# A change to a kernel

A Trainium2 kernel in raw Bass. Each change is traced through the code before it is run; then its result is given, and at the end why.

## The inputs

From the reference program:

~~~python
D_MODEL = 1024
BATCH = 1
SEQ = 256
DEPTH = 2
EPS = 1e-6
ROPE_THETA = 10000.0
D_FF = 2816
CONV_K = 4
BLOCK = 128
D_MIX = 2 * D_MODEL
SSD_WIDTH = D_MIX // 2
SSD_HEAD_DIM = 64
SSD_HEADS = SSD_WIDTH // SSD_HEAD_DIM
SSD_GROUPS = 2
SSD_STATE = 128
SSD_CONV_DIM = SSD_WIDTH + 2 * SSD_GROUPS * SSD_STATE
SSD_CHUNK = 128
ML_WIDTH = D_MIX - SSD_WIDTH
ML_HEADS = 4
ML_V_DIM = ML_WIDTH // ML_HEADS
ML_QK_DIM = ML_V_DIM // 2
ML_CHUNK = 128
HY_SPLITS = (SSD_WIDTH, SSD_CONV_DIM, SSD_HEADS, ML_HEADS * ML_QK_DIM, ML_HEADS * ML_QK_DIM,
             ML_WIDTH, ML_WIDTH, ML_HEADS, ML_HEADS)
HY_IN = sum(HY_SPLITS)
ATT_HEAD_DIM = 64
ATT_HEADS = D_MODEL // ATT_HEAD_DIM
IDX_HEADS = ATT_HEADS // 2
IDX_DIM = ATT_HEAD_DIM
TOPK_MAX = 256
SA_SPLITS = (ATT_HEADS * ATT_HEAD_DIM, ATT_HEAD_DIM, ATT_HEAD_DIM, IDX_HEADS * IDX_DIM, IDX_DIM, IDX_HEADS)
SA_IN = sum(SA_SPLITS)
N_EVEN = (DEPTH + 1) // 2
N_ODD = DEPTH // 2
GRID_W = 64
NA_HEADS = 8
NA_HEAD_DIM = 64
def setup_inputs(seed=0):
    out = dict(first_inputs(seed))
    for name, value in second_inputs(seed + 1).items():
        if name != "x":
            out[name + "_2"] = value
    return out
def setup_inputs(seed=0):
    import zlib
    import numpy as np
    out = dict(_drawn_inputs(seed))
    spreads = {}
    factors = {'hy_conv_b': 2.89,
     'hy_d_skip': 3.611,
     'hy_igate_bias': 64.0,
     'hy_mlstm_norm': 3.438,
     'sa_q_norm': 8.0,
     'sa_k_norm': 8.0,
     'na_q_norm_2': 8.0,
     'na_k_norm_2': 8.0,
     'na_rpb_2': 5.971,
     'gla_gf_up_2': 2.669,
     'gla_gf_bias_2': 22.546,
     'gla_gb_bias_2': 43.04,
     'gla_out_norm_2': 3.886,
     'mla_cq_norm_2': 8.0,
     'mla_ckv_norm_2': 8.0,
     'mla_q_norm_2': 8.0,
     'mla_k_norm_2': 8.0,
     'ffn2_norm_2': 2.696,
     'gla_gb_up_2': 8.0}
    for name, (base, spread) in spreads.items():
        noise = np.random.default_rng([zlib.crc32(name.encode()), seed]).standard_normal(out[name].shape)
        drawn = base * np.exp(spread * noise) if base else spread * noise
        out[name] = __import__('jax').numpy.asarray(drawn.astype(out[name].dtype))
    for name, factor in factors.items():
        out[name] = (out[name] * factor).astype(out[name].dtype)
    return out
~~~

## The kernel

This version passes the check below. Parts that the changes do not touch are left out, as marked.

~~~python
from contextlib import ExitStack
import concourse.bass as bass
import numpy as np
from concourse import mybir
F32 = mybir.dt.float32
F32R = mybir.dt.float32r
BF16 = mybir.dt.bfloat16
I32 = mybir.dt.int32
ALU = mybir.AluOpType
ACT = mybir.ActivationFunctionType
AX = mybir.AxisListType
P = 128
S = 256
TT = S // P
D = 1024
KD = D // P
# ... lines 17 to 19 left out
NEG = -1e30
TAKEN_KEY = -3e38
SLOTS = 4
# ... lines 23 to 25 left out
COLS = 256
CHUNKS = FF // COLS
# ... lines 28 to 38 left out
HY_Q = HY_DT + SSD_H
HY_K = HY_Q + 512
HY_V = HY_K + 512
HY_O = HY_V + 1024
HY_IG = HY_O + 1024
HY_FG = HY_IG + ML_H
SA_H, SA_IH, SA_D = 16, 8, 64
# ... lines 46 to 52 stand in the diff
NA_H = 8
RPB_R, RPB_C = 2 * WIN_R - 1, 2 * WIN_C - 1
GLA_H, GLA_DK, GLA_DV, GLA_C = 4, 64, 128, 64
MLA_H, MLA_NOPE, MLA_R, MLA_DV = 4, 128, 64, 128
MLA_QK = MLA_NOPE + MLA_R
Z_NQ, Z_NK, Z_NV = 0, 512, 1024
Z_GQ, Z_GK, Z_GV, Z_GR, Z_GL = 1536, 1792, 2048, 2560, 3072
# ... lines 60 to 62 left out
Z_W = [min(COLS, Z_IN - i * COLS) for i in Z_TILES]
# ... lines 64 to 66 left out
R_SAQ, R_SAK, R_NAQ, R_NAK = 0, 64, 128, 192
R_GB, R_MQ, R_MK = 256, 768, 960
N_ROW = 1152
C_ID, C_CAUS_T, C_INV = 0, 128, 256
N_EARLY = 288
C_CAUS, C_WIN, C_LE, C_GT, C_GE, C_LT = 288, 800, 864, 992, 1120, 1248
C_COS, C_SIN, C_REV = 1376, 1440, 1504
N_CONST = 1632
FFN_PIECES = [SLOT] * (3 * CHUNKS)
MIXER_PIECES = [[SLOT] * (6 + 4 + 12 + 8), [KD * w for w in SA_W] + [SLOT] * 4]
MIXER_PIECES += [[KD * w for w in Z_W] + [SLOT] * (4 + 2 + 4 + 2) + [2 * MLA_H * MLA_QK, SLOT] + [SLOT] * (4 + 2 + 4)] * 2
STAGES = 3 * len(MIXER_PIECES)
PIECES = [n for m in MIXER_PIECES for n in FFN_PIECES + m + FFN_PIECES]
def constants():
# ... lines 81 to 83 left out
    c[:, C_CAUS_T:C_CAUS_T + P] = np.where(i <= j, 0, NEG)
# ... lines 85 to 92 left out
    for at, m in ((C_LE, i <= j), (C_GT, i > j), (C_GE, i >= j), (C_LT, i < j)):
# ... lines 94 to 102 left out
class Tally:
    def __init__(self):
        self.at = {}
    def __call__(self, sem, n=1):
        self.at[sem.name] = self.at.get(sem.name, 0) + n
        return self.at[sem.name]
class Banks:
    def __init__(self):
        self.next, self.uses, self.filled = 0, [0] * 4, [0] * 4
    def take(self, by_piece=False):
        b = self.next
        self.next = (b + 1) % 4
        self.uses[b] += 1
        self.filled[b] += not by_piece
        return b
class Thread:
    def __init__(self, e, step):
        self.e, self.step = e, step
        self.see, self.banks, self.piece = Tally(), Banks(), 0
    def link(self, ins):
        ins.then_inc(self.step, 1)
        self.e.wait_ge(self.step, self.see(self.step))
    def done(self, ins, sem):
        ins.then_inc(sem, 1)
        self.e.wait_ge(sem, self.see(sem))
def two_blocks(nc, A, out):
    with ExitStack() as ctx:
        def sb(name, shape, dt=F32, where=ctx):
            return where.enter_context(nc.sbuf_tensor(name, shape, dt))
        def sem(name):
            return ctx.enter_context(nc.semaphore(name))
        xT = sb("xT", [P, KD, S])
        hT = sb("hT", [P, 2, KD, S], F32R)
# ... lines 136 to 161 left out
        rope1 = sb("rope1", [P, 2, TT, 32])
        squares = sb("squares", [P, 2048])
# ... lines 164 to 176 left out
        with ExitStack() as m:
            later_const = sb("later_const", [P, N_CONST - N_EARLY], where=m)
            rows = sb("rows", [P, N_ROW], where=m)
            gate_up = sb("gate_up", [16, 2, 256], where=m)
        ctx.enter_context(nc.sbuf_tensor("later_room", [P, TT * SSD_W + ML_H * S], F32))
        with ExitStack() as m:
# ... lines 183 to 196 left out
            xde = squares[:, 0:1024]
            state = squares[:, 1024:2048].rearrange("p (g n) -> p g n", g=SSD_G)
# ... lines 199 to 205 left out
        with ExitStack() as m:
            soft = sb("soft", [P, 3, TT, S], where=m)
            soft_pT = sb("soft_pT", [P, 2, 512], where=m)
            soft_m = sb("soft_m", [P, 2, 2, TT], where=m)
            soft_r = sb("soft_r", [P, 2, TT], where=m)
            with ExitStack() as g:
                sa = sb("sa", [P, TT, SA_IN], where=g)
                sa_kd = sb("sa_kd", [P, TT, 2, P], where=g)
                sa_qT = sb("sa_qT", [P, 8, S], where=g)
# ... lines 215 to 224 stand in the diff
            brT = gated[:, :, :, :].rearrange("p q a (k s) -> p q (a k) s", s=S)
            with ExitStack() as g:
                na_bias = sb("na_bias", [P, NA_H, TT, S], where=g)
                na_qT = sb("na_qT", [P, 4, S], where=g)
                na_kT = silu_gate[:, :, :].rearrange("p a (k s) -> p (a k) s", s=S)
            with ExitStack() as g:
                ep = sb("ep", [P, 2, 2, S], where=g)
# ... lines 232 to 239 left out
                am = squares[:, 0:512].rearrange("p (d a n) -> p d a n", d=2, a=TT)
                glT = squares[0:16, 512:1024].rearrange("p (d s) -> p d s", d=2)
                a_in = squares[:, 1024:2048].rearrange("p (h a n) -> p h a n", h=GLA_H, a=TT)
# ... lines 243 to 251 left out
            z_rt = squares[:, :].rearrange("p (n a c) -> p n a c", n=4, a=TT)
        acc = ctx.enter_context(nc.psum_tensor("acc", [P, 4, 512], F32))
        bank = ctx.enter_context(nc.psum_tensor("bank", [P, 4, 512], F32))
        raw_in = [sem(f"raw_in{i}") for i in range(SLOTS)]
        hi_ready, lo_ready = sem("hi_ready"), sem("lo_ready")
        flip_hi = sem("flip_hi")
        full = [sem(f"bank_full{i}") for i in range(4)]
# ... lines 259 to 265 stand in the diff
        out_done = sem("out_done")
        setup_v, setup_a = sem("setup_vector"), sem("setup_scalar")
        silu_ready, gate_made, gated_ready = sem("silu_ready"), sem("gate_made"), sem("gated_ready")
        acc_full, acc_taken = sem("acc_full"), sem("acc_taken")
        x_ready, hT_hi, hT_ready = sem("x_ready"), sem("hT_hi"), sem("hT_ready")
        x_squares, sums_ready, sums_full = sem("x_squares"), sem("sums_ready"), sem("sums_full")
        root_col_ready, root_row_full, root_row_ready = sem("root_col_ready"), sem("root_row_full"), sem("root_row_ready")
        gate_scaled = sem("gate_scaled")
        mix_ready = sem("mix_ready")
        x_token = sem("x_token")
        norm_src, squares_ready = sem("norm_src"), sem("squares_ready")
        flip_src = sem("flip_src")
        to_act, to_dve, dve_operand, act_operand = (
            sem("vector_to_scalar"), sem("scalar_to_vector"), sem("vector_operand"), sem("scalar_operand"))
        score_ready, prob_ready, softmax_ready = sem("score_ready"), sem("prob_ready"), sem("softmax_ready")
        x_final = sem("x_final")
        steps = {n: sem(f"{n}_step") for n in ("pe", "act", "dve", "pool", "sp")}
        ident = const[:, C_ID:C_ID + P]
        def late(at, n):
            return later_const[:, at - N_EARLY:at - N_EARLY + n]
        reverse = late(C_REV, P)
        def selector(n, h):
            return const[0:n, C_ID + h:C_ID + h + 1].to_broadcast([n, P])
        def bank_of(b):
            return bank[:, b, :]
        def halves(b, w=COLS):
            return bank[:, b, :].rearrange("p (a c) -> p a c", a=2)[:, :, 0:w]
# ... lines 293 to 298 left out
        def all_taken(t):
            for b in range(4):
                if t.banks.uses[b]:
                    t.e.wait_ge(taken[b], t.banks.uses[b])
        def claim(t, by_piece=False):
            b = t.banks.take(by_piece)
            if t.banks.uses[b] > 1:
                t.e.wait_ge(taken[b], t.banks.uses[b] - 1)
            return b
        def filled(t):
            b = t.banks.take()
            t.e.wait_ge(full[b], t.banks.filled[b])
            return b
        def load(t, src, i=None):
            n = t.piece
            t.piece += 1
            t.e.wait_ge(piece_done, later(n + 1, i, LOOP))
            k = src.shape[1]
            dst = raw[:, n % SLOTS, 0:k * src.shape[2]].rearrange("p (k c) -> p k c", k=k)
            t.e.dma_start(dst, src).then_inc(raw_in[n % SLOTS], 16)
# ... lines 319 to 328 left out
        def split_hi(t, n, i=None):
            if n < len(PIECES):
                size = PIECES[n]
                t.e.wait_ge(raw_in[n % SLOTS], later(16 * (n // SLOTS + 1), i, 16 * LOOP // SLOTS))
                t.e.activation(part_hi[:, n % SLOTS, 0:size], raw[:, n % SLOTS, 0:size], ACT.Copy).then_inc(hi_ready, 1)
        def split_lo(t, n, i=None):
            if n < len(PIECES):
                size = PIECES[n]
                t.e.wait_ge(hi_ready, later(n + 1, i, LOOP))
                t.e.tensor_tensor(part_lo[:, n % SLOTS, 0:size], raw[:, n % SLOTS, 0:size],
                                  part_hi[:, n % SLOTS, 0:size].bitcast(F32), ALU.subtract).then_inc(lo_ready, 1)
        def next_hi(t):
            t.piece += 1
            split_hi(t, t.piece - 1 + LEAD)
        def next_lo(t):
            t.piece += 1
            split_lo(t, t.piece - 1 + LEAD)
        def through(t):
            return SLOTS + t.piece
        def arrived(t, i=None, n=None):
            if n is None:
                n = t.piece
                t.piece += 1
            t.e.wait_ge(lo_ready, later(n + 1, i, LOOP))
            return n % SLOTS
        def slot_cols(s, part, w=COLS):
            return parts[part][:, s, 0:KD * w].rearrange("p (k c) -> p k c", k=KD)
        def slot_rows(s, part, n=D):
            return parts[part][:, s, 0:2 * n].rearrange("p (k c) -> p k c", k=2)
# ... lines 358 to 375 left out
        def ffn_up(t, c, s, which, hT_k=None, between=None):
# ... lines 377 to 387 left out
            mm.then_inc(piece_done, 1)
        def down_tile(pe, rows_hl, moving, d, first, last):
            for g, w in PASSES:
                mm = pe.matmul(acc[:, d // 2, (d % 2) * S:(d % 2 + 1) * S], rows_hl(w)[:, d * P:(d + 1) * P], moving(g),
                               start=(first and d % 2 == 0 and g + w == 0), stop=(last and g == 1),
                               skip_group_check=True)
            return mm
        def ffn_down(pe, c, s, first=False, last=False):
            for d in range(KD):
# ... lines 397 to 399 left out
                if last and d in (1, 3, 5):
                    mm.then_inc(acc_full, 1)
            mm.then_inc(piece_done, 1)
        def ffn_tensor(t, k):
            pe = t.e
            all_taken(t)
            ffn_up(t, 0, arrived(t), 0, hT_waits(t))
# ... lines 407 to 485 left out
        def acc_is_free(t):
            t.e.wait_ge(acc_taken, 4 * t.acc_uses)
            t.e.wait_ge(root_row_ready, t.roots)
            t.acc_uses += 1
        def hT_waits(t):
            n = t.see(hT_ready, KD) - KD
            return lambda k: t.e.wait_ge(hT_ready, n + k + 1)
# ... lines 493 to 538 left out
        def pre_vector(t, at, scale):
            dve = t.e
            def add(b):
# ... lines 542 to 564 left out
        def rms_scalar(t, src, n, d):
            act = t.e
            act.wait_ge(norm_src, t.see(norm_src))
            sq = squares[:, 0:n * d]
            if len(src.shape) == 3:
                sq = sq.rearrange("p (n d) -> p n d", n=n)
            else:
                sq = sq.rearrange("p (a n d) -> p a n d", a=TT, d=d)
            act.activation(sq, src, ACT.Square).then_inc(squares_ready, 1)
            t.see(squares_ready)
# ... lines 575 to 607 left out
        def rms_vector(t, src, n, d, behind_sum=None):
            dve = t.e
            y = mean_root_vector(t, n, d, behind_sum)
            if len(src.shape) == 3:
                yb = y.unsqueeze(2).to_broadcast([P, n, d])
            else:
                yb = y.rearrange("p (a n) -> p a n", a=TT).unsqueeze(3).to_broadcast([P, TT, n // TT, d])
            t.link(dve.tensor_tensor(src, src, yb, ALU.mult))
        def flip_tensor(t, src, n, rows_out=P, order=None):
            pe = t.e
            pe.wait_ge(flip_src, t.see(flip_src))
            for k0 in range(0, n, 2):
                b = claim(t)
                for k in range(k0, min(k0 + 2, n)):
                    for a in range(TT):
                        o = (k - k0) * S + a * P
                        mm = pe.transpose(bank[0:rows_out, b, o:o + P], src(k, a), ident if order is None else order)
                mm.then_inc(full[b], 1)
# ... lines 626 to 644 left out
        def flip_scalar(t, dst, n, scale=None, rows_out=P):
            flip_out(t, dst, n, scale, rows_out, 0)
        def flip_alone_scalar(t, dst, n):
            for k0 in range(0, n, 2):
                m = min(2, n - k0)
                b = filled(t)
                t.e.activation(dst[:, k0:k0 + m, :], bank[:, b, 0:m * S].rearrange("p (k s) -> p k s", s=S), ACT.Copy)\
                    .then_inc(taken[b], 1)
        def flip_alone_vector(t, n):
            t.e.sem_inc(flip_src, 1)
            for k0 in range(0, n, 2):
                t.banks.take()
        def flip_vector(t, dst, n, scale=None, rows_out=P):
            t.e.sem_inc(flip_src, 1)
            flip_out(t, dst, n, scale, rows_out, 1)
        def gain_col(at):
            return lambda k: gain[:, at + k:at + k + 1]
        def split_flip_scalar(t, dst, n, scale=None):
# ... lines 663 to 670 left out
        def split_flip_vector(t, dst, n, scale=None, signal=True):
# ... lines 672 to 684 left out
        def project_tensor(t, widths, feature_major=False, hT_k=None, root=False):
            pe = t.e
            for i, w in enumerate(widths):
# ... lines 688 to 707 left out
                hT_k = None
        def project_scalar(t, dsts, func=ACT.Copy):
            for dst in dsts:
                b = t.banks.take(by_piece=True)
                next_hi(t)
                t.e.wait_ge(piece_done, through(t))
                for a in range(TT):
                    ins = t.e.activation(dst[:, a, :], halves(b, dst.shape[-1])[:, a, :], func,
                                         scale=root_col[:, a:a + 1])
                ins.then_inc(taken[b], 1)
        def project_vector(t, n):
            for _ in range(n):
                t.banks.take(by_piece=True)
                next_lo(t)
# ... lines 722 to 725 left out
        def project_rows_vector(t, dsts, scale=1.0):
# ... lines 727 to 733 left out
        def down_tensor(t, actT, n, hT_k=None):
            pe = t.e
            acc_is_free(t)
            for k0 in range(0, n, 2):
                s = arrived(t)
                for d in range(KD):
                    for k in (k0, k0 + 1):
                        if hT_k and d == 0:
                            hT_k(k)
                        mm = down_tile(pe, lambda w: slot_rows(s, w)[:, k - k0, :], lambda g: actT[:, g, k, :], d, k == 0,
                                       k == n - 1)
                    if k0 == n - 2 and d in (1, 3, 5):
                        mm.then_inc(acc_full, 1)
                mm.then_inc(piece_done, 1)
        def down_scalar(t, n, to_x=False):
            for _ in range(n // 2 - (1 if to_x else 0)):
                next_hi(t)
        def down_vector(t, n):
            for _ in range(n // 2 - 1):
                next_lo(t)
        def rotate(t, lo, hi, cos, sin, heads, tmp):
            dve = t.e
            c = cos.unsqueeze(2).to_broadcast([P, TT, heads, 32])
            s = sin.unsqueeze(2).to_broadcast([P, TT, heads, 32])
            v = [tmp[:, n, :, 0:heads * 32].rearrange("p a (h c) -> p a h c", c=32) for n in range(4)]
            dve.tensor_tensor(v[0], lo, c, ALU.mult)
            dve.tensor_tensor(v[1], hi, s, ALU.mult)
            dve.tensor_tensor(v[2], lo, s, ALU.mult)
            t.link(dve.tensor_tensor(v[3], hi, c, ALU.mult))
            dve.tensor_tensor(lo, v[0], v[1], ALU.subtract)
            t.link(dve.tensor_tensor(hi, v[2], v[3], ALU.add))
        def attend_tensor(t, heads, parts, value, dv, base, order=None, fill=None):
# ... lines 766 to 795 left out
        def attend_scalar(t, heads, dst, fill=None):
            act = t.e
            for i in range(heads + 3):
                if i < heads:
                    t.banks.take()
                    act.wait_ge(score_ready, t.see(score_ready))
                    for a in range(TT):
                        ins = act.activation(soft[:, i % 3, a, :], soft[:, i % 3, a, :], ACT.Exp,
                                             bias=soft_m[:, i % 2, 0, a:a + 1], accum_out=soft_m[:, i % 2, 1, a:a + 1])
                    ins.then_inc(prob_ready, 1)
                if fill:
                    fill(i)
                if 2 <= i <= heads + 1:
                    b = filled(t)
                    act.activation(soft_pT[:, i % 2, :], bank_of(b), ACT.Copy).then_inc(taken[b], 1)
                    act.wait_ge(taken[b], t.banks.uses[b])
                    act.sem_inc(act_operand, 1)
                if i >= 3:
                    b = filled(t)
                    o, r, dv = dst(i - 3)
                    act.activation(o(0), bank[r:r + dv, b, 0:S], ACT.Copy).then_inc(flip_hi, 1)
        def attend_vector(t, heads, scale, bias, dst, fill=None):
# ... lines 818 to 857 left out
        def hybrid_tensor(t):
# ... lines 859 to 861 left out
            hT_k = hT_waits(t)
# ... lines 863 to 1046 left out
        def hybrid_vector(t):
# ... lines 1048 to 1079 left out
            dve.sem_inc(to_act, 1)
# ... lines 1081 to 1113 left out
            dve.sem_inc(to_act, 1)
            project_vector(t, 1)
            dve.wait_ge(to_dve, t.see(to_dve))
            dve.sem_inc(dve_operand, 1)
# ... lines 1118 to 1127 left out
            caus = const[:, C_CAUS_T:C_CAUS_T + P]
# ... lines 1129 to 1134 left out
            for h in range(0, SSD_H, 2):
# ... lines 1136 to 1140 left out
                dve.wait_ge(taken[b], t.banks.uses[b])
                s3 = seg[:, (h // 2) % 2, :].rearrange("p (k n) -> p k n", n=P)
                dve.tensor_tensor(s3, s3, caus.unsqueeze(1).to_broadcast([P, 4, P]), ALU.add).then_inc(to_act, 1)
                if h == 0:
# ... lines 1145 to 1147 left out
                    dve.sem_inc(dve_operand, 1)
# ... lines 1149 to 1151 left out
            dve.sem_inc(dve_operand, 1)
# ... lines 1153 to 1155 left out
            dve.wait_ge(acc_full, t.see(acc_full))
            t.done(dve.tensor_tensor(xs[:, :, :], xs[:, :, :], acc2(), ALU.add), acc_taken)
            dve.sem_inc(acc_taken, 3)
            t.see(acc_taken, 3)
            t.banks.take(), t.banks.take()
            for g in range(SSD_G):
# ... lines 1162 to 1166 left out
                dve.wait_ge(taken[b], t.banks.uses[b])
# ... lines 1168 to 1171 left out
            dve.tensor_tensor(kw[:, :, :], bank_of(b).rearrange("p (h n) -> p h n", h=ML_H),
                              cols[:, 0, 56:60].unsqueeze(2).to_broadcast([P, ML_H, P]), ALU.mult).then_inc(taken[b], 1)
            for h in range(ML_H):
                t.banks.take()
            for h in range(0, ML_H, 2):
                b = filled(t)
                s4 = seg[:, (h // 2) % 2, :].rearrange("p (j c n) -> p j c n", j=2, c=TT)
                a4 = cols[:, :, 48 + h:50 + h].rearrange("p c j -> p j c").unsqueeze(3).to_broadcast([P, 2, TT, P])
                dve.tensor_tensor(s4, bank_of(b).rearrange("p (j c n) -> p j c n", j=2, c=TT), a4, ALU.add)\
                    .then_inc(taken[b], 1)
                dve.wait_ge(taken[b], t.banks.uses[b])
                s3 = seg[:, (h // 2) % 2, :].rearrange("p (k n) -> p k n", n=P)
                dve.tensor_tensor(s3, s3, caus.unsqueeze(1).to_broadcast([P, 4, P]), ALU.add).then_inc(to_act, 1)
                b = filled(t)
# ... lines 1186 to 1188 left out
            b = filled(t)
            dve.tensor_tensor(qw[:, :, :], bank_of(b).rearrange("p (h n) -> p h n", h=ML_H), mq[:, :, P:S], ALU.mult)\
                .then_inc(taken[b], 1)
            rms_vector(t, xs[:, :, :].rearrange("p a (g d) -> p (a g) d", g=2), 4, 512)
            for _ in range(8):
                t.banks.take()
            all_taken(t)
# ... lines 1196 to 1199 left out
            t.link(dve.reciprocal(hden[:, 1, :], hden[:, 0, :]))
            h4 = xd[:, :, :].rearrange("p c (h d) -> p c h d", h=ML_H)
            t.link(dve.tensor_tensor(h4, hm[:, :, :, 0:ML_V], hden[:, 1, :].rearrange("p (c h) -> p c h", c=TT)
                                     .unsqueeze(3).to_broadcast([P, TT, ML_H, ML_V]), ALU.mult))
            y = mean_root_vector(t, 8, 256, lambda: split_flip_vector(t, yT[:, :, 0:8, :], 8, gain_col(G_SSD)))
            for n in range(8):
                c, h = n // ML_H, n % ML_H
                v = xd[:, c, h * ML_V:(h + 1) * ML_V]
                ins = dve.scalar_tensor_tensor(v, v, y[:, n:n + 1], og[:, c, h * ML_V:(h + 1) * ML_V], ALU.mult,
                                               ALU.mult)
            t.link(ins)
# ... lines 1211 to 1243 stand in the diff
                return lambda part: dst[r:r + 64, part, h // 2, :], r, 64
            return at
# ... lines 1246 to 1328 stand in the diff
                    load_cols(t, A["w_in_2"][l], Z_GT + n * D + i * COLS)
            for i, w in zip(Z_TILES, Z_W):
                load_cols(t, A["w_in_2"][l], i * COLS, w)
            load_gates(0)
            for r in (0, 2):
                load_rows(t, A["w_br_na_2"][l], r)
# ... lines 1335 to 1345 left out
        def gate_tensor(t):
            return lambda i: project_tensor(t, [COLS]) if i in GATE_STEPS else None
        def gate_scalar(t):
            return lambda i: gate_quarter(t, GATE_STEPS.index(i)) if i in GATE_STEPS else None
        def gate_quarter(t, n):
            project_scalar(t, [gt[:, :, n * COLS:(n + 1) * COLS]], func=ACT.Sigmoid)
        def gate_vector(t):
            return lambda i: project_vector(t, 1) if i in GATE_STEPS else None
        def branch_tensor(t):
            pe = t.e
            acc_is_free(t)
            for k0 in (0, 2):
                s = arrived(t)
                for a in range(TT):
# ... lines 1360 to 1365 left out
                    if k0 and a == 0:
                        mm.then_inc(acc_full, 1)
                mm.then_inc(piece_done, 1)
        def na_tensor(t, l):
            flip_tensor(t, lambda k, a: z[:, a, Z_NQ + k * P:Z_NQ + (k + 1) * P], 4, order=reverse)
            flip_tensor(t, lambda k, a: z[:, a, Z_NK + k * P:Z_NK + (k + 1) * P], 4)
            lo = lambda h: 64 * (h % 2)
            attend_tensor(t, NA_H, lambda h, a: [(na_qT[lo(h):lo(h) + 64, h // 2, a * P:(a + 1) * P],
                                                  na_kT[lo(h):lo(h) + 64, h // 2, :])],
                          lambda h, st: z[:, st, Z_NV + h * 64:Z_NV + (h + 1) * 64], 64, lo, order=reverse,
                          fill=gate_tensor(t))
# ... lines 1377 to 1390 left out
        def branch_vector(t, n):
            dve = t.e
            down_vector(t, 4)
            for a in range(TT):
                acc_filled(t, 3 * a)
                for h in range(2 if n == 2 and a else 1):
                    w = D // 2 if n == 2 and a else D
                    c = slice(h * w, (h + 1) * w)
                    dst = gt if n else mix
# ... lines 1400 to 1406 left out
            dve.sem_inc(acc_taken, 4)
# ... lines 1408 to 1410 left out
        def gla_tensor(t, l):
# ... lines 1412 to 1417 left out
            mm.then_inc(full[b], 1)
# ... lines 1419 to 1421 left out
            for d in range(2):
# ... lines 1423 to 1426 left out
                mm.then_inc(full[b], 1)
            project_tensor(t, [COLS] * 2)
            pe.wait_ge(dve_operand, t.see(dve_operand))
            for d, incl, rest in ((0, C_LE, C_GT), (1, C_GE, C_LT)):
# ... lines 1431 to 1435 left out
                mm.then_inc(full[b], 1)
# ... lines 1437 to 1440 left out
                mm.then_inc(full[b], 1)
            project_tensor(t, [COLS])
            pe.wait_ge(dve_operand, t.see(dve_operand))
            for h in range(GLA_H):
# ... lines 1445 to 1451 left out
                mm.then_inc(full[b], 1)
            for d in range(2):
                for half in range(2):
# ... lines 1455 to 1465 left out
                    mm.then_inc(full[b], 1)
# ... lines 1467 to 1522 left out
        def gla_vector(t, l):
# ... lines 1524 to 1527 left out
            for d in range(2):
                b = filled(t)
                bias = rows[:, R_GB + d * 256:R_GB + (d + 1) * 256]
# ... lines 1531 to 1635 left out
        def mla_vector(t, l):
# ... lines 1637 to 1647 left out
            cos = late(C_COS, 64).rearrange("p (a c) -> p a c", a=TT)
            sin = late(C_SIN, 64).rearrange("p (a c) -> p a c", a=TT)
# ... lines 1650 to 1686 left out
        def triple_scalar(t, l):
# ... lines 1688 to 1693 left out
            for n, at, heads, d, _ in Z_NORMS:
                project(done, n)
                done = n
                if n == 5:
                    for b in range(4):
                        t.e.wait_ge(taken[b], t.banks.uses[b])
# ... lines 1700 to 1740 left out
        def flip_gains_scalar(t):
            b = filled(t)
            t.e.activation(gain[:, :], bank[:, b, 0:N_GA + N_GB], ACT.Copy).then_inc(taken[b], 1)
            t.e.wait_ge(taken[b], t.banks.uses[b])
        block = ctx.enter_context(nc.Block())
        @block.sync
        def _(sp):
# ... lines 1748 to 1763 left out
        at = 0
# ... lines 1765 to 1769 left out
        at = 0
# ... lines 1771 to 1791 left out
        def _(act):
            t = Thread(act, steps["act"])
            for dst, src in firsts:
                act.dma_start(dst, src).then_inc(first_in, 16)
# ... lines 1796 to 1801 left out
            act.activation(w_gates_s[:, 0, :, :], w_gates[:, :, :], ACT.Copy).then_inc(setup_a, 1)
            act.wait_ge(to_act, t.see(to_act))
            act.activation(rope1[:, 1, :, :].rearrange("p a c -> p (a c)"), rope_t[:, 0, :], ACT.Sin)
            act.activation(rope1[:, 0, :, :].rearrange("p a c -> p (a c)"), rope_t[:, 1, :], ACT.Sin).then_inc(to_dve, 1)
# ... lines 1806 to 1813 left out
            for c in range(4):
                b = filled(t)
                act.activation(x_tok[:, :, c * S:(c + 1) * S], halves(b), ACT.Copy).then_inc(x_token, 1)
        @block.gpsimd
        def _(pool):
            t = Thread(pool, steps["pool"])
            with nc.allow_non_contiguous_dma(reason="one position and one bias per partition"):
                for dst, src in smalls:
                    pool.dma_start(dst, src).then_inc(small_in, 16)
            pool.wait_ge(first_in, ALL_FIRST)
            pool.wait_ge(small_in, ALL_SMALL)
            pool.wait_ge(piece_done, SLOTS + len(FFN_PIECES) + len(MIXER_PIECES[0]) - 7)
            pool.dma_start(later_const[:, :], A["constants"][:, N_EARLY:N_CONST]).then_inc(later_in, 16)
            pool.dma_start(rows[:, R_SAQ:R_SAQ + 64], A["sa_q_norm"][0].partition_broadcast(P)).then_inc(later_in, 16)
            pool.dma_start(rows[:, R_SAK:R_SAK + 64], A["sa_k_norm"][0].partition_broadcast(P)).then_inc(later_in, 16)
            def layer_rows(l):
                for at, n, v in ((R_NAQ, 64, A["na_q_norm_2"]), (R_NAK, 64, A["na_k_norm_2"]),
                                 (R_GB, 256, A["gla_gf_bias_2"]), (R_GB + 256, 256, A["gla_gb_bias_2"]),
                                 (R_MQ, 192, A["mla_q_norm_2"]), (R_MK, 192, A["mla_k_norm_2"])):
                    pool.dma_start(rows[:, at:at + n], v[l].partition_broadcast(P)).then_inc(later_in, 16)
                for d, v in enumerate((A["gla_gf_up_2"], A["gla_gb_up_2"])):
# ... lines 1835 to 1846 stand in the diff
                if l:
                    layer_rows(l)
                rpb = A["na_rpb_2"]
                for a in range(TT):
                    for half in range(2):
                        for r in range(ROWS):
                            row = r - (2 * a + half) + WIN_R - 1
                            src = bass.AP(tensor=rpb.tensor,
                                          offset=(l * NA_H * RPB_R + row) * RPB_C + WIN_C - GRID_W,
                                          ap=[[1, GRID_W], [RPB_R * RPB_C, NA_H], [1, GRID_W]])
                            dst = na_bias[half * 64:(half + 1) * 64, :, a, r * GRID_W:(r + 1) * GRID_W]
                            pool.dma_start(dst, src).then_inc(bias_in, 16)
                pool.wait_ge(bias_in, 16 * 4 * ROWS * (l + 1))
                for h in range(NA_H):
                    v = na_bias[:, h, :, :].rearrange("p a (r c) -> p (a r) c", c=GRID_W)
                    t.link(pool.tensor_tensor(v, v, win.unsqueeze(1).to_broadcast([P, TT * ROWS, GRID_W]), ALU.add))
                pool.sem_inc(bias_ready, 1)
        @block.vector
        def _(dve):
# ... lines 1866 to 1870 left out
            t.banks.take()
            all_taken(t)
# ... lines 1873 to 1896 left out
            dve.sem_inc(to_act, 1)
            dve.wait_ge(to_dve, t.see(to_dve))
            for n in range(4):
# ... lines 1900 to 1904 left out
                if n in (1, 2):
                    dve.sem_inc(bias_room, 1)
# ... lines 1907 to 1911 left out
        def _(pe):
            t = Thread(pe, steps["pe"])
            t.acc_uses = t.roots = 0
            pe.sem_inc(piece_done, SLOTS)
# ... lines 1916 to 1919 left out
            pe.transpose(bank[:, b, N_GA:N_GA + N_GB], gain_rows[0:N_GB, 1, :], const[0:N_GB, C_ID:C_ID + N_GB])\
                .then_inc(full[b], 1)
            for c in range(4):
# ... lines 1923 to 1926 left out
                mm.then_inc(acc_full, 1)
# ... lines 1928 to 1932 left out
            for c in range(4):
# ... lines 1934 to 1939 left out
                mm.then_inc(full[b], 1)
# ... lines 1941 to 1962 left out
~~~

## The check

Each version is built for the chip and then run in the instruction-level simulator with its race detector on. The run must end, and the outputs must be finite and agree with the reference within bounds. A version can fail by a data race, a semaphore race, a deadlock, NaN or inf, wrong values, a read of memory that it has not written, or a refusal by the build. The simulator fills memory that was never written with NaN and refuses most reads of bytes that still belong to an earlier tile. The race detector takes semaphore waits and drains, with what follows from them, as order. Queue order serves between TensorE's matmuls and transposes, except in the row-tile case below; on another engine it does not order a compute instruction's write after an earlier compute instruction's read, whatever the distance. It also counts as data races, when nothing orders them, two engines on one PSUM bank and 32-partition quadrant, reads included; two matmuls from different row tiles of one tiling mode into one bank and quadrant; and two Pool instructions in which different Q7 cores both read or both write the same 16 partitions, the cores being counted from each operand's start partition. A wait on an engine's compute instruction covers its earlier compute instructions. Most reads of SBUF or PSUM bytes last written under another tensor's name are refused, padding included.

## Change 1, to the kernel above

~~~diff
--- before.py
+++ after.py
@@ -46,7 +46,9 @@
 SA_IN = SA_H * SA_D + 2 * SA_D + SA_IH * SA_D + SA_D + SA_IH
 SA_K, SA_V, SA_QI = 1024, 1088, 1152
 SA_KI, SA_WI = SA_QI + SA_IH * SA_D, SA_QI + SA_IH * SA_D + SA_D
-SA_W = [COLS] * 6 + [SA_IN - 6 * COLS]
+SA_TILES = (4, 5, 6, 0, 1, 2, 3)
+SA_W = [min(COLS, SA_IN - i * COLS) for i in SA_TILES]
+SA_ROW = P + S
 TOPK = min(256, S // 4)
 GRID_W, WIN_R, WIN_C = 64, 8, 16
 ROWS = S // GRID_W
@@ -215,10 +217,16 @@
                 sa_kT = sb("sa_kT", [P, 1, S], where=g)
                 sa_qiT = sb("sa_qiT", [P, 4, S], where=g)
                 sa_kiT = sb("sa_kiT", [P, 1, S], where=g)
-                sa_sc = sb("sa_sc", [P, TT, S], where=g)
+                sa_sc = sb("sa_sc", [P, SA_ROW], where=g)
                 sa_m8 = sb("sa_m8", [P, TT, 8], where=g)
-                sa_bias = sb("sa_bias", [P, TT, S], where=g)
-                sa_rt = sb("sa_rt", [P, 4, TT, SA_H * 32], where=g)
+                sa_bias = sb("sa_bias", [P, SA_ROW], F32R, where=g)
+                sa_ident = sb("sa_ident", [P, P], F32R, where=g)
+                sa_index = sb("sa_index", [P, SA_IH, SA_ROW], where=g)
+                sa_rope = sb("sa_rope", [P, 4, TT, 32], where=g)
+                sa_prob = sb("sa_prob", [P, 3, SA_ROW], where=g)
+                sa_pT = sb("sa_pT", [P, 2, SA_ROW], where=g)
+                sa_m = sb("sa_m", [P, 2, 2, TT], where=g)
+                sa_r = sb("sa_r", [P, 2, TT], where=g)
             z = sb("z", [P, TT, Z_IN], where=m)
             mix = sb("mix", [P, TT, D], where=m)
             gt = sb("gt", [P, TT, D], where=m)
@@ -259,7 +267,10 @@
         taken = [sem(f"bank_taken{i}") for i in range(4)]
         piece_done = sem("piece_done")
         first_in, small_in, later_in = sem("first_in"), sem("small_in"), sem("later_in")
-        queries_normed, queries_rotated = sem("queries_normed"), sem("queries_rotated")
+        sa_score, sa_max, sa_exp, sa_norm = sem("sa_score_full"), sem("sa_max_ready"), sem("sa_exp_ready"), sem("sa_norm_ready")
+        sa_flip, sa_flipped, sa_value = sem("sa_flip_full"), sem("sa_flipped"), sem("sa_value_full")
+        sa_out_hi, sa_out_lo = sem("sa_out_hi"), sem("sa_out_lo")
+        sa_mask = sem("sa_mask_ready")
         bias_in = sem("na_bias_in")
         bias_ready = sem("na_bias_ready")
         bias_room = sem("na_bias_room")
@@ -1211,33 +1222,84 @@
             split_flip_vector(t, yT[:, :, 8:16, :], 8, gain_col(G_ML))
             down_vector(t, 16)
         def sparse_sync(t):
-            for i, w in enumerate(SA_W):
+            for i, w in zip(SA_TILES, SA_W):
                 load_cols(t, A["sa_w_in"][0], i * COLS, w)
             for r in range(0, 8, 2):
                 load_rows(t, A["sa_w_out"][0], r)
+        SA_PARTS = ((0, 0, P), (1, P, S))
+        def index_tensor(t, h0):
+            pe = t.e
+            all_taken(t)
+            for h in range(h0, h0 + 4):
+                b = claim(t)
+                r = 64 * (h % 2)
+                for a, o, n in SA_PARTS:
+                    mm = pe.matmul(bank[:, b, o:o + n], sa_qiT[r:r + 64, h // 2, a * P:(a + 1) * P],
+                                   sa_kiT[r:r + 64, 0, 0:n], start=True, stop=True)
+                mm.then_inc(full[b], 1)
+        def out_rows_tensor(t, k0):
+            pe = t.e
+            s = arrived(t)
+            for d in range(KD):
+                for k in (k0, k0 + 1):
+                    mm = down_tile(pe, lambda w: slot_rows(s, w)[:, k - k0, :], lambda g: hT[:, g, k, :], d, k == 0,
+                                   k == KD - 1)
+                if k0 == KD - 2 and d in (1, 3, 5):
+                    mm.then_inc(acc_full, 1)
+            mm.then_inc(piece_done, 1)
+        OUT_STEPS = (8, 12, 16)
         def sparse_tensor(t):
             pe = t.e
             all_taken(t)
-            project_tensor(t, SA_W, hT_k=hT_waits(t), root=True)
+            project_tensor(t, SA_W[0:5], hT_k=hT_waits(t), root=True)
             all_taken(t)
             flip_tensor(t, lambda k, a: sa[:, a, SA_QI + k * P:SA_QI + (k + 1) * P], 4)
             flip_tensor(t, lambda k, a: sa_kd[:, a, 1, :], 1)
-            all_taken(t)
-            for h in range(SA_IH):
-                b = claim(t)
-                r = 64 * (h % 2)
-                for a in range(TT):
-                    mm = pe.matmul(bank[:, b, a * S:(a + 1) * S], sa_qiT[r:r + 64, h // 2, a * P:(a + 1) * P],
-                                   sa_kiT[r:r + 64, 0, :], start=True, stop=True)
-                mm.then_inc(full[b], 1)
-            flip_tensor(t, lambda k, a: sa[:, a, k * P:(k + 1) * P], 8)
+            project_tensor(t, SA_W[5:6])
+            index_tensor(t, 0)
+            project_tensor(t, SA_W[6:7])
+            index_tensor(t, 4)
             flip_tensor(t, lambda k, a: sa_kd[:, a, 0, :], 1)
+            flip_tensor(t, lambda k, a: sa[:, a, k * P:(k + 1) * P], 4)
+            flip_tensor(t, lambda k, a: sa[:, a, (k + 4) * P:(k + 5) * P], 4)
+            all_taken(t)
+            acc_is_free(t)
+            pe.wait_ge(sa_mask, 1)
             lo = lambda h: 64 * (h % 2)
-            attend_tensor(t, SA_H, lambda h, a: [(sa_qT[lo(h):lo(h) + 64, h // 2, a * P:(a + 1) * P],
-                                                  sa_kT[lo(h):lo(h) + 64, 0, :])],
-                          lambda h, st: sa[:, st, SA_V:SA_V + SA_D], 64, lo)
-            all_taken(t)
-            down_tensor(t, hT, 8)
+            for i in range(SA_H + 3):
+                if i < SA_H:
+                    if i > 1:
+                        pe.wait_ge(sa_exp, i - 1)
+                    b = i % 2
+                    pe.matmul(bank[:, b, 0:SA_ROW], sa_ident[:, :], sa_bias[:, :], start=True, stop=False,
+                              skip_group_check=True)
+                    for a, o, n in SA_PARTS:
+                        mm = pe.matmul(bank[:, b, o:o + n], sa_qT[lo(i):lo(i) + 64, i // 2, a * P:(a + 1) * P],
+                                       sa_kT[lo(i):lo(i) + 64, 0, 0:n], start=False, stop=True, skip_group_check=True)
+                    mm.then_inc(sa_score, 1)
+                if i in OUT_STEPS:
+                    pe.wait_ge(sa_out_lo, i - 4)
+                    out_rows_tensor(t, 2 * OUT_STEPS.index(i))
+                h = i - 2
+                if 0 <= h < SA_H:
+                    pe.wait_ge(sa_norm, h + 1)
+                    if h:
+                        pe.wait_ge(sa_flipped, h)
+                    for n, o in enumerate((0, P, 2 * P)):
+                        mm = pe.transpose(bank[:, 2, o:o + P], sa_prob[:, h % 3, o:o + P], ident)
+                    mm.then_inc(sa_flip, 1)
+                h = i - 3
+                if h >= 0:
+                    pe.wait_ge(sa_flipped, h + 1)
+                    if h > 1:
+                        pe.wait_ge(sa_out_lo, h - 1)
+                    r = lo(h)
+                    pe.matmul(bank[r:r + 64, 3, 0:S], sa[:, 0, SA_V:SA_V + SA_D], sa_pT[:, h % 2, 0:S],
+                              start=True, stop=False, skip_group_check=True)
+                    pe.matmul(bank[r:r + 64, 3, P:S], sa[:, 1, SA_V:SA_V + SA_D], sa_pT[:, h % 2, S:SA_ROW],
+                              start=False, stop=True, skip_group_check=True).then_inc(sa_value, 1)
+            pe.wait_ge(sa_out_lo, SA_H)
+            out_rows_tensor(t, 6)
         def pair_of(dst):
             def at(h):
                 r = 64 * (h % 2)
@@ -1246,83 +1308,158 @@
         def head_views(ap, at, heads, d=64):
             v = ap[:, :, at:at + heads * d].rearrange("p a (h d) -> p a h d", d=d)
             return v
-        def index_score(h):
-            return sa_rt[:, h % 4, :, S * (h // 4):S * (h // 4 + 1)]
+        def index_scalar(t, h0):
+            for h in range(h0, h0 + 4):
+                b = filled(t)
+                t.e.activation(sa_index[:, h, :], bank[:, b, 0:SA_ROW], ACT.Relu).then_inc(taken[b], 1)
+        def flip_scaled_scalar(t, dst, n, scale=1.0):
+            for k0 in range(0, n, 2):
+                m = min(2, n - k0)
+                b = filled(t)
+                t.e.activation(dst[:, k0:k0 + m, :], bank[:, b, 0:m * S].rearrange("p (k s) -> p k s", s=S), ACT.Copy,
+                               scale=scale).then_inc(taken[b], 1)
         def sparse_scalar(t):
-            tiles = [sa[:, :, i * COLS:i * COLS + w] for i, w in enumerate(SA_W)]
-            t.e.wait_ge(root_col_ready, t.see(root_col_ready))
+            act = t.e
+            tiles = [sa[:, :, i * COLS:i * COLS + w] for i, w in zip(SA_TILES, SA_W)]
+            act.wait_ge(root_col_ready, t.see(root_col_ready))
             project_scalar(t, tiles[0:1])
             root_row_scalar(t)
             project_scalar(t, tiles[1:4])
-            rms_scalar(t, head_views(sa, 0, SA_H), TT * SA_H, 64)
-            project_scalar(t, tiles[4:6])
             rms_scalar(t, sa[:, :, SA_K:SA_K + 64], TT, 64)
-            project_scalar(t, tiles[6:])
-            flip_scalar(t, sa_qiT, 4)
-            flip_scalar(t, sa_kiT, 1)
-            t.e.wait_ge(queries_rotated, 1)
-            for h in range(SA_IH):
-                b = filled(t)
-                t.e.activation(index_score(h), halves(b), ACT.Relu).then_inc(taken[b], 1)
-            flip_alone_scalar(t, sa_qT, 8)
-            flip_alone_scalar(t, sa_kT, 1)
-            attend_scalar(t, SA_H, pair_of(hT))
-            down_scalar(t, 8, to_x=True)
+            project_scalar(t, tiles[4:5])
+            flip_scaled_scalar(t, sa_qiT, 4)
+            flip_scaled_scalar(t, sa_kiT, 1)
+            rms_scalar(t, head_views(sa, 0, 8), TT * 8, 64)
+            project_scalar(t, tiles[5:6])
+            index_scalar(t, 0)
+            project_scalar(t, tiles[6:7])
+            index_scalar(t, 4)
+            rms_scalar(t, head_views(sa, 512, 8), TT * 8, 64)
+            flip_scaled_scalar(t, sa_kT, 1)
+            flip_scaled_scalar(t, sa_qT[:, 0:4, :], 4, float(SA_D) ** -0.5)
+            flip_scaled_scalar(t, sa_qT[:, 4:8, :], 4, float(SA_D) ** -0.5)
+            for i in range(SA_H + 3):
+                if i < SA_H:
+                    act.wait_ge(sa_max, i + 1)
+                    for a, o, n in SA_PARTS:
+                        ins = act.activation(sa_prob[:, i % 3, o:o + n], bank[:, i % 2, o:o + n], ACT.Exp,
+                                             bias=sa_m[:, i % 2, 0, a:a + 1], accum_out=sa_m[:, i % 2, 1, a:a + 1])
+                    ins.then_inc(sa_exp, 1)
+                if i in OUT_STEPS:
+                    next_hi(t)
+                h = i - 2
+                if 0 <= h < SA_H:
+                    act.wait_ge(sa_flip, h + 1)
+                    act.activation(sa_pT[:, h % 2, :], bank[:, 2, 0:SA_ROW], ACT.Copy).then_inc(sa_flipped, 1)
+                h = i - 3
+                if h >= 0:
+                    act.wait_ge(sa_value, h + 1)
+                    r = 64 * (h % 2)
+                    act.activation(hT[r:r + 64, 0, h // 2, :], bank[r:r + 64, 3, 0:S], ACT.Copy).then_inc(sa_out_hi, 1)
+        def query_vector(t, h0):
+            rt = squares[:, :].rearrange("p (n a c) -> p n a c", n=4, a=TT)
+            v = head_views(sa, h0 * 64, 8)
+            rms_vector(t, v, TT * 8, 64)
+            rotate_gained(t, v[:, :, :, 0:32], v[:, :, :, 32:64], 8, rt)
+            t.e.sem_inc(flip_src, 1)
+        def rotate_gained(t, lo, hi, heads, tmp):
+            dve = t.e
+            tab = lambda n: sa_rope[:, n, :, :].unsqueeze(2).to_broadcast([P, TT, heads, 32])
+            v = [tmp[:, n, :, 0:heads * 32].rearrange("p a (h c) -> p a h c", c=32) for n in range(4)]
+            for n, src in enumerate((lo, hi, lo, hi)):
+                ins = dve.tensor_tensor(v[n], src, tab(n), ALU.mult)
+            t.link(ins)
+            dve.tensor_tensor(lo, v[0], v[1], ALU.subtract)
+            t.link(dve.tensor_tensor(hi, v[2], v[3], ALU.add))
+        def index_vector(t, h0):
+            dve = t.e
+            for h in range(h0, h0 + 4):
+                b = t.banks.take()
+                dve.wait_ge(taken[b], t.banks.uses[b])
+                for a, o, n in SA_PARTS:
+                    ins = dve.scalar_tensor_tensor(sa_sc[:, o:o + n], sa_index[:, h, o:o + n],
+                                                   sa[:, a, SA_WI + h:SA_WI + h + 1],
+                                                   late(C_CAUS + a * S, n) if h == 0 else sa_sc[:, o:o + n],
+                                                   ALU.mult, ALU.add)
+                t.link(ins)
         def sparse_vector(t):
             dve = t.e
             cos, sin = rope1[:, 0, :, :], rope1[:, 1, :, :]
             rt = squares[:, :].rearrange("p (n a c) -> p n a c", n=4, a=TT)
             root_col_vector(t)
             dve.wait_ge(later_in, later_loaded(0))
-            project_vector(t, 4)
             t.see(root_row_ready)
-            all_taken(t)
-            rms_vector(t, head_views(sa, 0, SA_H), TT * SA_H, 64, lambda: project_vector(t, 1))
-            dve.sem_inc(queries_normed, 1)
-            project_vector(t, 1)
+            dve.tensor_copy(sa_ident[:, :], ident)
+            g_lo, g_hi = (rows[:, R_SAQ + n:R_SAQ + n + 32].unsqueeze(1).to_broadcast([P, TT, 32]) for n in (0, 32))
+            for n, (table, g) in enumerate(((cos, g_lo), (sin, g_hi), (sin, g_lo), (cos, g_hi))):
+                ins = dve.tensor_tensor(sa_rope[:, n, :, :], table, g, ALU.mult)
+            t.link(ins)
+            project_vector(t, 3)
             all_taken(t)
             v = head_views(sa, SA_K, 1)
-            rms_vector(t, sa[:, :, SA_K:SA_K + 64], TT, 64)
-            t.link(dve.tensor_tensor(v, v, rows[:, R_SAK:R_SAK + 64].unsqueeze(1).unsqueeze(1)
-                                     .to_broadcast([P, TT, 1, 64]), ALU.mult))
-            rotate(t, v[:, :, :, 0:32], v[:, :, :, 32:64], cos, sin, 1, rt)
-            project_vector(t, 1)
-            all_taken(t)
-            for n in range(2):
-                ins = dve.tensor_copy(sa_kd[:, :, 0, n * 64:(n + 1) * 64], sa[:, :, SA_K:SA_K + 64])
-            t.link(ins)
             for at, n in ((SA_QI, SA_IH), (SA_KI, 1)):
-                v = head_views(sa, at, n)
-                rotate(t, v[:, :, :, 0:32], v[:, :, :, 32:64], cos, sin, n, rt)
+                q = head_views(sa, at, n)
+                rotate(t, q[:, :, :, 0:32], q[:, :, :, 32:64], cos, sin, n, rt)
             t.link(dve.tensor_scalar(sa[:, :, SA_WI:SA_WI + SA_IH], sa[:, :, SA_WI:SA_WI + SA_IH],
                                      float(SA_IH) ** -0.5 * float(SA_D) ** -0.5, None, ALU.mult))
             dve.tensor_copy(sa_kd[:, :, 1, 0:64], sa[:, :, SA_KI:SA_KI + 64])
             t.link(dve.tensor_copy(sa_kd[:, :, 1, 64:128], sa[:, :, SA_KI:SA_KI + 64]))
-            flip_vector(t, sa_qiT, 4)
-            flip_vector(t, sa_kiT, 1)
-            caus = late(C_CAUS, TT * S).rearrange("p (a s) -> p a s", a=TT)
-            for h in range(SA_IH):
-                b = t.banks.take()
-                dve.wait_ge(taken[b], t.banks.uses[b])
-                for a in range(TT):
-                    ins = dve.scalar_tensor_tensor(sa_sc[:, a, :], index_score(h)[:, a, :],
-                                                   sa[:, a, SA_WI + h:SA_WI + h + 1],
-                                                   caus[:, a, :] if h == 0 else sa_sc[:, a, :], ALU.mult, ALU.add)
+            dve.sem_inc(flip_src, 2)
+            rms_vector(t, sa[:, :, SA_K:SA_K + 64], TT, 64, lambda: project_vector(t, 1))
+            t.link(dve.tensor_tensor(v, v, rows[:, R_SAK:R_SAK + 64].unsqueeze(1).unsqueeze(1)
+                                     .to_broadcast([P, TT, 1, 64]), ALU.mult))
+            rotate(t, v[:, :, :, 0:32], v[:, :, :, 32:64], cos, sin, 1, rt)
+            for n in range(2):
+                ins = dve.tensor_copy(sa_kd[:, :, 0, n * 64:(n + 1) * 64], sa[:, :, SA_K:SA_K + 64])
+            t.link(ins)
+            dve.sem_inc(flip_src, 1)
+            project_vector(t, 1)
+            all_taken(t)
+            query_vector(t, 0)
+            for _ in range(3):
+                t.banks.take()
+            project_vector(t, 1)
+            index_vector(t, 0)
+            project_vector(t, 1)
+            index_vector(t, 4)
+            all_taken(t)
+            query_vector(t, 8)
+            for _ in range(5):
+                t.banks.take()
+            for _ in range(TOPK // 8):
+                for a, o, n in SA_PARTS:
+                    ins = dve.max(sa_m8[:, a, :], sa_sc[:, o:o + n])
                 t.link(ins)
-            dve.wait_ge(queries_rotated, 1)
-            flip_alone_vector(t, 8)
-            flip_alone_vector(t, 1)
-            for _ in range(TOPK // 8):
-                for a in range(TT):
-                    ins = dve.max(sa_m8[:, a, :], sa_sc[:, a, :])
+                for a, o, n in SA_PARTS:
+                    ins = dve.match_replace(sa_sc[:, o:o + n], sa_m8[:, a, :], sa_sc[:, o:o + n], TAKEN_KEY)
                 t.link(ins)
-                for a in range(TT):
-                    ins = dve.match_replace(sa_sc[:, a, :], sa_m8[:, a, :], sa_sc[:, a, :], TAKEN_KEY)
-                t.link(ins)
-            t.link(dve.tensor_scalar(sa_bias[:, :, :], sa_sc[:, :, :], 0.5 * TAKEN_KEY, NEG, ALU.is_gt, ALU.mult))
-            t.link(dve.tensor_tensor(sa_bias[:, :, :], sa_bias[:, :, :], caus, ALU.add))
-            attend_vector(t, SA_H, float(SA_D) ** -0.5, lambda h: sa_bias[:, :, :], pair_of(hT))
-            down_vector(t, 8)
+            t.link(dve.tensor_scalar(sa_sc[:, :], sa_sc[:, :], 0.5 * TAKEN_KEY, NEG, ALU.is_gt, ALU.mult))
+            for a, o, n in SA_PARTS:
+                ins = dve.tensor_tensor(sa_bias[:, o:o + n], sa_sc[:, o:o + n], late(C_CAUS + a * S, n), ALU.add)
+            ins.then_inc(sa_mask, 1)
+            for i in range(SA_H + 3):
+                if i < SA_H:
+                    dve.wait_ge(sa_score, i + 1)
+                    for a, o, n in SA_PARTS:
+                        ins = dve.tensor_reduce(sa_m[:, i % 2, 0, a:a + 1], bank[:, i % 2, o:o + n], AX.X, ALU.max,
+                                                negate=True)
+                    ins.then_inc(sa_max, 1)
+                h = i - 1
+                if 0 <= h < SA_H:
+                    dve.wait_ge(sa_exp, h + 1)
+                    t.link(dve.reciprocal(sa_r[:, h % 2, :], sa_m[:, h % 2, 1, :]))
+                    for a, o, n in SA_PARTS:
+                        ins = dve.tensor_scalar(sa_prob[:, h % 3, o:o + n], sa_prob[:, h % 3, o:o + n],
+                                                sa_r[:, h % 2, a:a + 1], None, ALU.mult)
+                    ins.then_inc(sa_norm, 1)
+                if i in OUT_STEPS:
+                    next_lo(t)
+                h = i - 3
+                if h >= 0:
+                    dve.wait_ge(sa_out_hi, h + 1)
+                    r = 64 * (h % 2)
+                    dve.tensor_tensor(hT[r:r + 64, 1, h // 2, :], bank[r:r + 64, 3, 0:S],
+                                      hT[r:r + 64, 0, h // 2, :].bitcast(F32), ALU.subtract).then_inc(sa_out_lo, 1)
         def triple_sync(t, l):
             def load_gates(n):
                 for i in range(4):
@@ -1835,12 +1972,6 @@
                     pool.dma_start(gate_up[:, d, :], v[l]).then_inc(later_in, 16)
             layer_rows(0)
             pool.wait_ge(later_in, later_loaded(0))
-            pool.wait_ge(queries_normed, 1)
-            v = head_views(sa, 0, SA_H)
-            t.link(pool.tensor_tensor(v, v, rows[:, R_SAQ:R_SAQ + 64].unsqueeze(1).unsqueeze(1)
-                                      .to_broadcast([P, TT, SA_H, 64]), ALU.mult))
-            rotate(t, v[:, :, :, 0:32], v[:, :, :, 32:64], rope1[:, 0, :, :], rope1[:, 1, :, :], SA_H, sa_rt)
-            pool.sem_inc(queries_rotated, 1)
             win = late(C_WIN, GRID_W)
             for l in range(DEPTH):
                 pool.wait_ge(bias_room, l + 1)
~~~

### Trace

1. The hunks in order:
- SA_TILES=(4,5,6,0,1,2,3), SA_W reordered, SA_ROW=384.
- SBUF: `sa_sc`, `sa_bias` reshaped (bias now F32R); `sa_rt` removed; `sa_ident`, `sa_index`, `sa_rope`, `sa_prob`, `sa_pT`, `sa_m`, `sa_r` added.
- Semaphores: two `queries_*` removed, ten `sa_*` added.
- Sync: load order follows SA_TILES.
- PE: projections interleaved with index scores; an explicit attention loop on banks 0/1 (scores), 2 (transposes), 3 (values); the output projection is spread over steps 8, 12, 16 and the end.
- ACT and DVE: matching loops; query rotation moves to DVE with gains folded into `sa_rope`.
- Pool: its query rotation and waits are removed.

2. Space. Per partition: `sa_rt` frees 16384 B, `sa_sc` and `sa_bias` free 512 B each. Added: 512 + 12288 + 1024 + 4608 + 3072 + 48. Growth is 4144 B in group `g`, which closes before `z`, `mix`, `gt` and the later groups are placed. The printed parts of `g` come to about 55 KB. `z` (more than 3072 columns, two tiles) with `mix` and `gt` takes over 40 KB, and `na_bias`, `na_qT` add 20 KB. The later group is the larger, so the peak does not rise on the printed lines.

3. Pieces. Tiles 4,5,6,0,1,2,3 have widths 256,256,200,256,256,256,256. `PIECES` is built from the same SA_W and ACT destinations use the same zip. next_hi: 1+3+1+1+1=7, then 3. next_lo: 3+1+1+1+1=7, then 3. The removed down helpers also made 8//2-1=3 calls. The counts agree.

4. Bank rotation. PE: 5 projections, 2+1 flips, 1, 4, 1, 4, then 1+2+2. ACT: 1+3+1, 2+1, 1, 4, 1, 4, 1+2+2. DVE: 3+1+1, three takes, 1, 4, 1, 4, five takes. All three sequences match, and `by_piece` is used only on projections.

5. Can the preamble deadlock? DVE's first all_taken needs three projections, which ACT drains without waiting for DVE's norms. DVE then increments flip_src by 2 and requests the K norm; ACT answers after projection 4. PE flips after five projections. DVE's third flip_src increment follows the K rotation, the fourth follows query_vector(0), the fifth query_vector(8). PE consumes them as qi, ki, kd, q0, q4. ACT's norms come in the order K, q0, q8, as DVE asks. The chain advances.

6. Readiness of columns. Q/K index and weights lie in tiles 4,5,6 (columns 1024 to 1735), the first three loaded. Heads 0-7 use columns 0-511, tiles 0 and 1, covered by all_taken after five. Heads 8-15 use tiles 2 and 3, covered by all_taken after index_vector(4). Every sa read has its writer first.

7. `squares` is now written by DVE rotations early. Do earlier users remain? all_taken after three projections covers ACT's second projection, which follows root_row_scalar on ACT. Each rotate ends in t.link before the norm request, and rms_vector links before rotate_gained. Earlier readers are finished.

8. `sa_rope`: tables cos·g_lo, sin·g_hi, sin·g_lo, cos·g_hi meet lo, hi, lo, hi; v0-v1 and v2+v3 give the gained rotation. The rows are waited for by `later_in`. The tables are linked before use. `sa_ident` is written by DVE as F32R before that link, and reaches PE through `sa_mask`.

9. Index and mask. Bank columns 0:128 hold query tile 0 against keys 0:128; 128:384 hold tile 1 against keys 0:256. `sa_index` copies 0:384, all written. `late(C_CAUS + a*S, n)` picks the same keys. Keys beyond 128 are causally masked for tile 0, so dropping them changes no admitted key. A taken key gives 0, any other NEG, then the causal mask is added: at worst -2e30, finite. The diagonal stays for each row, since rows with at most 64 valid keys take them all.

10. Scores. The identity matmul starts columns 0:384 and both QK matmuls add with start=False, so bits over the columns are set first, as the Trainium skill's PSUM page describes. Is there a row-tile race? The identity uses 128 rows; QK uses 64 rows at 64*(i%2). Bank i%2 therefore always meets the same 64-row tile, so two row tiles of one tiling mode never share it. The checked rule names one tiling mode; 128-row against 64-row is two.

11. Score bank reuse. i=0,1: all_taken precedes. i=2: PE waits sa_exp>=1, head 0 read by DVE (max) then ACT (exp). i=15: sa_exp>=14, head 13. DVE and ACT read one bank in turn through sa_max. No two engines meet on it.

12. `sa_prob[i%3]`: exp of head i follows ACT's wait on sa_flip for head i-3 one trip earlier, and that flip followed sa_norm. `sa_pT[h%2]`: ACT has waited for sa_value of head h-2 in the trip before. `sa_m` maximum: DVE waited for exp i-2 in trip i-1. `sa_m` sum: sa_max of head i follows the linked reciprocal of head i-2. `sa_r[h%2]`, last trip h=15: is the write ordered after the norm of head 13? sa_exp>=16 followed sa_max 16, an instruction after that norm on DVE, and a wait covers earlier ones. Ordered.

13. Bank 2: transposes of head h wait sa_flipped>=h. Three blocks give keys 0:128 over queries 0:256 in columns 0:256, and keys 128:256 over queries 128:256 in 256:384; the value matmuls use them so, the second accumulating into P:S.

14. Bank 3: heads alternate partitions 0-63 and 64-127. Head h waits sa_out_lo>=h-1, so head h-2 on the same quadrants is read out. DVE reads a half only after sa_out_hi. The zero region covers only the written quadrants, by the Trainium skill's PSUM page, so the other half keeps its bits.

15. Output. Step 8 waits sa_out_lo>=4, heads 0-3, rows k=0,1. Step 12 waits 8, step 16 waits 12, the end 16: rows 2-3, 4-5, 6-7. The needed heads left PE by trips 6, 10, 14, so no cycle. acc_is_free is called once, as before; start on k=0 and acc_full at k0=6 are unchanged.

16. After the loop. PE's sa_out_lo 16 and sa_norm 16 cover all outside readers of banks 0-3, so the next stage may claim them. Pool overwrites `na_bias` only after bias_room; DVE's last wait on sa_out_hi covers PE's value reads and ACT. The bias_room line's exact place is left out, but DVE's preceding order suffices after this loop.

17. Weighing: no fault followed. The riskiest new access is the 64-row accumulation onto the F32R identity product in banks 0/1; the bank-to-row-tile parity of step 10 closes it. The likely result is a pass, with a small reserve for F32R with fp32 accumulation and the unseen space total.

Verdict before the run: it passes the check (chance of passing: 85 in 100).

### Result

The version passed the check. It also gave the right result on a Trainium2 chip.

## Why change 1 passed

A near version failed with a data race:

~~~text
RaceCondition: Single-core race (core 0)
READ(hT) without proper synchronization with prior op WRITE(hT) which is Activation instruction #382, but this READ is only synchronized with Activation instructions through #381.
Prior Instruction I-1977 : ACT Activation wait:S[sa_value_full]>=4 out=[dt.float32r@hT_set+262400:[[4096, 64], [1, 256]]] in=[dt.float32@bank_set+132608:[[2048, 64], [1, 256]], 0, 1, 0] func=ActivationFunctionType.Copy  update:S[sa_out_hi]++1
[cut]
~~~

From that version to this one:

~~~diff
--- before.py
+++ after.py
@@ -1279,4 +1279,5 @@
                     mm.then_inc(sa_score, 1)
                 if i in OUT_STEPS:
+                    pe.wait_ge(sa_out_lo, i - 4)
                     out_rows_tensor(t, 2 * OUT_STEPS.index(i))
                 h = i - 2
~~~

The likeliest place to break is the output projection, which PE now starts while heads are still being written. `out_rows_tensor` reads `hT` rows `k0` and `k0 + 1`, heads 0-3 at step 8. By then PE's other waits reach less: in trip 7 `pe.wait_ge(sa_out_lo, h - 1)` is 3, for heads 0-2, and `pe.wait_ge(sa_flipped, h + 1)` is 5. ACT increments `sa_flipped` to 5 just before it copies head 3 into `hT`.

The near version lacks only `pe.wait_ge(sa_out_lo, i - 4)`. Its message names that write: the Activation with `S[sa_value_full]>=4`, head 3, from partition 64, #382, while the read is synchronized through #381. The reader is then likely PE's first output matmuls; the message does not print it. Head 3's low half, written by DVE, lacked order as well (not run).

With the line, 4 at step 8 means DVE's subtraction for head 3, which itself waited on `sa_out_hi` 4, so both halves are in place. Steps 12 and 16 wait 8 and 12 for heads 0-7 and 0-11, where trips 11 and 15 had reached only 7 and 11. The rule, from the message: a read must be synchronized with the prior write on another engine.

The trace in hindsight. The forecast was right. Step 15 decided it: thresholds 4, 8, 12 and 16 against heads 0-3, 4-7, 8-11 and 12-15, recounted and true. Step 17 named the bank parity of step 10 as the riskiest access; the near run shows the `hT` read was a close one too.

Step 9 is false in "The diagonal stays for each row": with `TOPK` 64, a row with more than 64 valid keys keeps only its 64 best-scored keys, and the diagonal may fall out. At least one valid key stays, which suffices for a finite softmax.

The pass settles the doubts of step 17, F32R operands and the space total. Steps 2 and 16 rested partly on left-out lines.

To carry over. When a projection is moved into the loop that produces its input, list the heads each piece reads and check that a wait counts the last of them, both halves; waits that recycle buffers may stop one head short.
